# A change to a kernel

A Trainium2 kernel in raw Bass. Each change is traced through the code before it is run; then its result is given, and at the end why.

## The inputs

From the reference program:

~~~python
D_MODEL = 1024
BATCH = 1
SEQ = 512
DEPTH = 1
CHUNK = 64
N_BACK = 8
BAND = (N_BACK + 1) * CHUNK
N_HEADS = 8
HEAD_DIM = 64
ATTN_WIDTH = N_HEADS * HEAD_DIM
REL_CLIP = 256
SG_BLOCK = 128
SG_GROUPS = 4
SG_WIDTH = 512
SG_GROUP_DIM = SG_WIDTH // SG_GROUPS
IN_WIDTH = 3 * ATTN_WIDTH + 2 * SG_WIDTH + 2 * D_MODEL
N_EXPERTS = 32
TOP_K = 4
D_FF = D_MODEL
SWIGLU_LIMIT = 7.0
SWIGLU_ALPHA = 1.702
MOE_BLOCK = 128
EPS = 1e-6
kernel_name = "chunked_attn_gmlp_gated_moe_block"
_drawn_inputs = setup_inputs
def setup_inputs(seed: int = 0) -> dict:
    key = jax.random.key(seed)
    ks = jax.random.split(key, 24)
    f32 = jnp.float32
    def nrm(k, shape, scale):
        return jax.random.normal(k, shape, f32) * scale
    return {
        "x": nrm(ks[0], (BATCH, SEQ, D_MODEL), 1.0),
        "norm1_g": 1.0 + nrm(ks[1], (DEPTH, D_MODEL), 0.02),
        "w_in": nrm(ks[2], (DEPTH, D_MODEL, IN_WIDTH), D_MODEL ** -0.5),
        "q_norm_g": 1.0 + nrm(ks[3], (DEPTH, HEAD_DIM), 0.02),
        "k_norm_g": 1.0 + nrm(ks[4], (DEPTH, HEAD_DIM), 0.02),
        "rel_bias": nrm(ks[5], (DEPTH, N_HEADS, 2 * REL_CLIP + 1), 0.5),
        "sg_ln_g": 1.0 + nrm(ks[6], (DEPTH, SG_WIDTH), 0.02),
        "sg_ln_b": nrm(ks[7], (DEPTH, SG_WIDTH), 0.02),
        "sg_w": nrm(ks[8], (DEPTH, SG_GROUPS, SG_BLOCK, SG_BLOCK), SG_BLOCK ** -0.5),
        "sg_b": 1.0 + nrm(ks[9], (DEPTH, SG_GROUPS, SG_BLOCK), 0.02),
        "w_branch_a": nrm(ks[10], (DEPTH, ATTN_WIDTH, D_MODEL), ATTN_WIDTH ** -0.5),
        "w_branch_b": nrm(ks[11], (DEPTH, SG_WIDTH, D_MODEL), SG_WIDTH ** -0.5),
        "w_out": nrm(ks[12], (DEPTH, D_MODEL, D_MODEL), D_MODEL ** -0.5),
        "norm2_g": 1.0 + nrm(ks[13], (DEPTH, D_MODEL), 0.02),
        "router_w": nrm(ks[14], (DEPTH, D_MODEL, N_EXPERTS), D_MODEL ** -0.5),
        "router_b": nrm(ks[15], (DEPTH, N_EXPERTS), 0.01),
        "w_gate_up": nrm(ks[16], (DEPTH, N_EXPERTS, D_MODEL, 2 * D_FF), D_MODEL ** -0.5),
        "b_gate_up": nrm(ks[17], (DEPTH, N_EXPERTS, 2 * D_FF), 0.01),
        "w_down": nrm(ks[18], (DEPTH, N_EXPERTS, D_FF, D_MODEL), D_FF ** -0.5),
        "b_down": nrm(ks[19], (DEPTH, N_EXPERTS, D_MODEL), 0.01),
    }
def setup_inputs(seed=0):
    import zlib
    import numpy as np
    out = dict(_drawn_inputs(seed))
    spreads = {}
    factors = {'q_norm_g': 3.838,
     'k_norm_g': 4.602,
     'sg_ln_g': 2.678,
     'sg_ln_b': 8.988,
     'sg_b': 2.817,
     'b_gate_up': 8.0,
     'b_down': 8.0,
     'router_b': 3.766}
    for name, (base, spread) in spreads.items():
        noise = np.random.default_rng([zlib.crc32(name.encode()), seed]).standard_normal(out[name].shape)
        drawn = base * np.exp(spread * noise) if base else spread * noise
        out[name] = jnp.asarray(drawn.astype(out[name].dtype))
    for name, factor in factors.items():
        out[name] = (out[name] * factor).astype(out[name].dtype)
    return out
~~~

## The kernel

This version passes the check below. Parts that the changes do not touch are left out, as marked.

~~~python
from contextlib import ExitStack
import concourse.bass as bass
from concourse import mybir
ALU = mybir.AluOpType
ACT = mybir.ActivationFunctionType
AX_X = mybir.AxisListType.X
F32 = mybir.dt.float32
I32 = mybir.dt.int32
U32 = mybir.dt.uint32
P = 128
SLOTS = 12
CHUNK = 2048
REG = 2048
NEG = -1e30
def block_kernel(nc, x, norm1_g, w_in, q_norm_g, k_norm_g, rel_bias, sg_ln_g, sg_ln_b, sg_w, sg_b,
                 w_branch_a, w_branch_b, w_out, norm2_g, router_w, router_b,
                 w_gate_up, b_gate_up, w_down, b_down, out):
    _, S, D = x.shape
    H, REL = rel_bias.shape[1:]
    DH = q_norm_g.shape[1]
    G = sg_w.shape[1]
    SGW = sg_ln_g.shape[1]
    AW = H * DH
    E = router_w.shape[2]
    FF = w_down.shape[2]
    TOPK = 4
    CLIP = (REL - 1) // 2
    LIMIT, ALPHA, EPS = 7.0, 1.702, 1e-6
    T = S // P
# ... lines 30 to 36 stand in the diff
    UNITS = 8 + 4 + 8 + 8 + 4
    U_BASE, B_BASE, A_BASE, O_BASE = 8, 12, 20, 28
# ... lines 39 to 48 left out
    for kind, base, col in (("b", B_BASE, gb0), ("a", A_BASE, ga0)):
        for half in range(2):
# ... lines 51 to 73 left out
    h2_rows = nc.dram_tensor("h2_rows", (S, D), F32, kind="Internal").ap()
    rel_rows = nc.dram_tensor("rel_rows", (H, 5 * P), F32, kind="Internal").ap()
    gu_rows = w_gate_up.rearrange("l e k n -> (l e k) n")
    down_rows = w_down.rearrange("l e k n -> (l e k) n")
    out_rows = out.rearrange("b s d -> (b s) d")
    x_rows = x.rearrange("b s d -> (b s) d")
    with ExitStack() as ctx:
        def sb(name, shape, dt=F32):
            return ctx.enter_context(nc.sbuf_tensor(name, shape, dt))
        def sem(name):
            return ctx.enter_context(nc.semaphore(name))
        ring = sb("ring", [P, SLOTS, CHUNK])
        work = sb("work", [P, 13 * REG])
        def region(r, off, n):
            return work[:, r * REG + off:r * REG + off + n]
# ... lines 89 to 92 left out
        x2 = region(2, 0, 2 * REG).rearrange("p (t d) -> p t d", t=T)
# ... lines 94 to 98 left out
        relM = region(9, 0, 1024).rearrange("p (b n) -> p b n", b=2)
        srow = region(9, 1024, 1024).rearrange("p (b n) -> p b n", b=2)
# ... lines 101 to 107 stand in the diff
        ln_b = region(12, 512, 512)
# ... lines 109 to 118 left out
        TE = T * E
        logits, chosen, weight, hit, before, place_a = (
            rt[:, n * TE:(n + 1) * TE].rearrange("p (t e) -> p t e", t=T) for n in range(6))
# ... lines 122 to 134 left out
        col_code = rt[0:E, 1164:1165]
# ... lines 136 to 156 stand in the diff
        mean = sb("mean", [P, 8])
        smax = sb("smax", [P, 2])
        nmax = sb("nmax", [P, 2])
        ssum = sb("ssum", [P, 2])
        rsum = sb("rsum", [P, 2])
# ... lines 162 to 169 stand in the diff
        PJ = ctx.enter_context(nc.psum_tensor("PJ", [P, 2, 1024], F32))
        SBK = ctx.enter_context(nc.psum_tensor("SBK", [P, 2, 512], F32))
        TT = ctx.enter_context(nc.psum_tensor("TT", [P, 1024], F32))
        PT, PV = TT[:, 0:512], TT[:, 512:1024]
        YD = SBK[:, :, :].rearrange("p b n -> p (b n)")
        arrived = [sem(f"arrived{j}") for j in range(SLOTS)]
        x_in = [sem(f"x_in{t}") for t in range(T)]
        rows_in, bias_in, sgw_in, rel_in_s, ln_in = (sem(n) for n in
            ("rows_in", "bias_in", "sgw_in", "rel_in_s", "ln_in"))
        rel_stored, relM_in, x_again, late_in = (sem(n) for n in ("rel_stored", "relM_in", "x_again", "late_in"))
        pool_made = sem("pool_made")
# ... lines 181 to 183 left out
        bias_turned, bias_ready = sem("bias_turned"), sem("bias_ready")
# ... lines 185 to 199 left out
        x2_ready, x2_sq, x2_var, x2_std, h2_ready = (sem(n) for n in
            ("x2_ready", "x2_sq", "x2_var", "x2_std", "h2_ready"))
        h2_stored, out_stored = sem("h2_stored"), sem("out_stored")
        h2_turned, h2T_ready, logits_ready = sem("h2_turned"), sem("h2T_ready"), sem("logits_ready")
        top_ready, top_exp, chosen_ready, counted = (sem(n) for n in
            ("top_ready", "top_exp", "chosen_ready", "counted"))
        extra_cols, extra_base, extra_hot, extra_ready, routed = (sem(n) for n in
# ... lines 207 to 228 stand in the diff
            return eng.value_load(table[0:1, bass.ds(at, 1)], min_val=0, max_val=most)
        block = ctx.enter_context(nc.Block())
        @block.sync
        def _(sp):
            for t in range(T):
                sp.dma_start(xin[:, t, :], x_rows[t * P:(t + 1) * P, :]).then_inc(x_in[t], 16)
            for c, (kind, col, _) in enumerate(chunks):
                if c >= SLOTS:
                    sp.wait_ge(unit_ready, chunks[c - SLOTS][2])
                if kind == "in":
                    src, n = w_in[0, :, col:col + PAIRC], PAIRC
                elif kind == "o":
                    src, n = w_out[0, :, col:col + PAIRC], PAIRC
                else:
                    src, n = (w_branch_a if kind == "a" else w_branch_b)[0, :, col:col + 512], 512
                sp.dma_start(ring[:, slot(c), :].rearrange("p (k n) -> p k n", n=n),
# ... lines 245 to 251 stand in the diff
                if j < KD:
                    sp.dma_start(ring[:, j, :], gu_rows[bass.ds(e * D + j * P, P), :]).then_inc(arrived[j], 16)
# ... lines 254 to 257 left out
            for j in range(SLOTS):
                sp.wait_ge(unit_ready, chunks[DENSE - SLOTS + j][2])
                expert_chunk(0, j)
# ... lines 261 to 266 stand in the diff
                    used(i - 1, j)
                    expert_chunk(i, j)
            sp.wait_ge(routed, 1)
            n_extra = load(sp, NX_AT, EXTRA)
# ... lines 271 to 279 left out
        def _(pool):
            made = [0]
            def link(ins):
                made[0] += 1
                ins.then_inc(pool_made, 1)
                pool.wait_ge(pool_made, made[0])
# ... lines 286 to 298 left out
            nc.gpsimd.affine_select(out=sgw_rows, in_=sgw_rows, compare_op=ALU.is_ge, fill=0.0, base=0,
                                    pattern=[[0, G], [-1, P]], channel_multiplier=1).then_inc(sgw_masked, 1)
            pool.wait_ge(rel_stored, 16)
            pool.wait_ge(wT_ready, 1)
            for h in range(H):
                if h >= 2:
                    pool.wait_ge(smax_ready, T * (h - 1))
                src = bass.AP(rel_rows.tensor, h * 5 * P, [[1, P], [1, 4 * P]])
                pool.dma_start(relM[:, h % 2, :], src).then_inc(relM_in, 16)
# ... lines 308 to 348 stand in the diff
            with pool.Fori(1, E) as i:
                n, nn = load(pool, i + N_AT, S), load(pool, i + (N_AT + 1), S)
                gather(nn, i + 1)
                scatter(n, i)
# ... lines 353 to 374 stand in the diff
            def link(ins):
                made[0] += 1
                ins.then_inc(act_chain, 1)
                act.wait_ge(act_chain, made[0])
            act.dma_start(rows[0:KD, :], norm1_g.rearrange("l (k p) -> (l k) p", p=P)).then_inc(rows_in, 16)
            for r, g in ((KD, q_norm_g), (KD + 1, k_norm_g)):
                for half in range(2):
                    act.dma_start(rows[r:r + 1, half * DH:(half + 1) * DH], g[0:1, :]).then_inc(rows_in, 16)
            act.dma_start(sgw_rows, sg_w[0].rearrange("g t s -> t g s")).then_inc(sgw_in, 16)
# ... lines 384 to 391 stand in the diff
                if t:
# ... lines 393 to 396 left out
            link(nc.scalar.activation(rstd[:, 0:T], stat[:, 0:T], ACT.Sqrt, bias=eps[:, 0:1], scale=1.0 / D))
# ... lines 398 to 404 stand in the diff
            for u in range(4):
# ... lines 406 to 410 left out
                nc.scalar.activation(scratch, PJ[:, u % 2, :], ACT.Square).then_inc(qk_sq, 1)
# ... lines 412 to 477 left out
            nc.scalar.activation(rstd[:, 0:T], stat[:, 0:T], ACT.Sqrt, bias=eps[:, 0:1],
                                 scale=1.0 / D).then_inc(x2_std, 1)
            for t in range(T):
                act.wait_ge(h2_turned, t + 1)
                nc.scalar.activation(h2T[:, :, t * P:(t + 1) * P],
                                     PJ[:, t % 2, :].rearrange("p (k n) -> p k n", k=KD), ACT.Copy).then_inc(h2T_ready, 1)
            for t in range(T):
                act.wait_ge(top_ready, 1)
# ... lines 486 to 525 stand in the diff
        @block.vector
        def _(dve):
            made = [0]
            def link(ins):
                made[0] += 1
                ins.then_inc(dve_chain, 1)
                dve.wait_ge(dve_chain, made[0])
# ... lines 533 to 667 left out
                link(nc.vector.max_index(top_i[:, t, :], top[:, t, :], logits[:, t, :]))
# ... lines 669 to 675 stand in the diff
                if k == 0:
                    link(nc.vector.tensor_tensor(chosen, ie, idx, ALU.is_equal))
# ... lines 678 to 722 left out
            J = EXTRA + 1
            link(nc.vector.tensor_copy(table[0:1, XE_AT:XE_AT + J], SBK[0:1, 0, 16:16 + J]))
            link(nc.vector.tensor_copy(table[0:1, XB_AT:XB_AT + J], SBK[0:1, 0, 32:32 + J]))
# ... lines 726 to 806 stand in the diff
                    dve.nop()
        @block.tensor
        def _(pe):
            mm = nc.tensor.matmul
            def have(c):
                pe.wait_ge(arrived[slot(c)], 16 * uses(c))
            def wchunk(c, n):
                return ring[:, slot(c), :].rearrange("p (k n) -> p k n", n=n)
# ... lines 815 to 822 stand in the diff
            for g in range(G):
                last = nc.tensor.transpose(SBK[:, 1, g * P:(g + 1) * P], sgw_rows[:, g, :], ident[:])
            last.then_inc(sgw_turned, 1)
            for t in range(T):
# ... lines 827 to 829 left out
                for k in range(KD):
                    last = nc.tensor.transpose(PJ[:, t % 2, k * P:(k + 1) * P], xin[:, t, k * P:(k + 1) * P], ident[:])
# ... lines 832 to 979 left out
            J = EXTRA + 1
            for b in range(3):
                mm(SBK[0:1, 0, 16:16 + J], col_eb[:, 0:1], oh_x[:, b, :], start=(b == 0), stop=(b == 2))
            for b in range(3):
                for again in range(b + 1):
                    mm(SBK[0:1, 0, 32:32 + J], col_eb[:, 1:2], oh_x[:, b, :], start=(b == 0), stop=(b == 2 and again == b))
# ... lines 986 to 1076 stand in the diff
        'w_branch_a', 'w_branch_b', 'w_out', 'norm2_g', 'router_w', 'router_b',
        'w_gate_up', 'b_gate_up', 'w_down', 'b_down']
# ... lines 1079 to 1094 left out
~~~

## The check

Each version is built for the chip and then run in the instruction-level simulator with its race detector on. The run must end, and the outputs must be finite and agree with the reference within bounds. A version can fail by a data race, a semaphore race, a deadlock, NaN or inf, wrong values, a read of memory that it has not written, or a refusal by the build. The simulator fills memory that was never written with NaN and refuses most reads of bytes that still belong to an earlier tile.

## Change 1, to the kernel above

~~~diff
--- before.py
+++ after.py
@@ -30,7 +30,8 @@
     KD = D // P
     FT = FF // P
     HP = H // 2
-    SIZES = (64, 96, 128)
+    SIZES = {64: [(64, 0)], 96: [(64, 0), (32, 512)], 128: [(128, 0)]}
+    ROUNDS = {64: [(0, 0, 256), (0, 256, 256)], 96: [(0, 0, 512), (1, 0, 256)], 128: [(0, 0, 512), (0, 512, 512)]}
     EXTRA = S * TOPK // P - 1
     PAIRC = 256
     assert T == 4 and KD == 8 and FT == 8 and AW == 512 and SGW == 512 and DH == 64 and G == 4
@@ -101,7 +102,7 @@
         prow = region(10, 0, 1024).rearrange("p (b n) -> p b n", b=2)
         pcol = region(10, 1024, 1024).rearrange("p (b n) -> p b n", b=2)
         scratch = region(11, 0, 1024)
-        bias_rows = region(11, 1024, 768).rearrange("p (c n) -> p c n", c=6)
+        bias_rows = region(11, 1024, 512).rearrange("p (c n) -> p c n", c=4)
         gate = region(11, 0, 1024).rearrange("p (b n) -> p b n", b=2)
         gated = region(11, 1024, 512)
         ln_g = region(12, 0, 512)
@@ -136,21 +137,25 @@
         oh_x = rt[0:E, 1170:1170 + 3 * (EXTRA + 1)].rearrange("p (b j) -> p b j", b=3)
         xg = region(9, 0, 1024)
         yrow = region(9, 1024, 1024)
-        xT = region(10, 0, 1024).rearrange("p (k n) -> p k n", k=KD)
-        hh = region(10, 1024, 1024).rearrange("p (m n) -> p m n", m=FT)
-        eg = region(11, 0, 1024).rearrange("p (m n) -> p m n", m=FT)
-        eu = region(11, 1024, 1024).rearrange("p (m n) -> p m n", m=FT)
-        es = region(7, 0, 1024).rearrange("p (m n) -> p m n", m=FT)
-        iota_s = region(8, 0, 512)
-        onehot = region(8, 512, 512).rearrange("p (t n) -> p t n", t=T)
-        yT = region(8, 1024, 1024).rearrange("p (m n) -> p m n", m=KD)
+        xt = region(10, 0, 1024)
+        hh = region(10, 1024, 1024)
+        gs = region(11, 0, 1024)
+        us = region(11, 1024, 1024)
+        eg = region(7, 0, 1024)
+        eu = region(7, 1024, 1024)
+        es = region(6, 0, 1024)
+        slots_128 = region(8, 0, 512)
+        slots_64 = region(8, 512, P)
+        slots_32 = region(8, 640, P)
+        onehot = region(8, 1024, 1024).rearrange("p (b t n) -> p b t n", b=2, t=T)
+        wTe = region(6, 1024, 512)
+        bd_rows = region(1, 0, 1024)
         ident = sb("ident", [P, P])
         ones = sb("ones", [P, P])
         before_m = sb("before_m", [P, P])
         rows = sb("rows", [P, P])
         colT = sb("colT", [P, 10])
-        biasT = sb("biasT", [P, E * 2 * FT + E * KD])
-        bguT, bdT = biasT[:, 0:E * 2 * FT], biasT[:, E * 2 * FT:]
+        bguT = sb("bguT", [P, E * 2 * FT])
         eps = sb("eps", [P, 1])
         stat = sb("stat", [P, 16])
         rstd = sb("rstd", [P, 16])
@@ -162,8 +167,9 @@
         pos = sb("pos", [P, T, E + 1])
         vals = sb("vals", [P, T, E + 1, 2])
         val_e = sb("val_e", [P, T, 2])
-        plan_i = sb("plan_i", [P, 2], I32)
-        plan_w = sb("plan_w", [P, 2])
+        copy_no = sb("copy_no", [P, 2])
+        plan_i = sb("plan_i", [P, 4], I32)
+        plan_w = sb("plan_w", [P, 4])
         tokn = sb("tokn", [P, T])
         table = sb("table", [1, 80], I32)
         N_AT, XE_AT, XB_AT, NX_AT = 0, E + 1, E + 1 + EXTRA + 1, E + 1 + 2 * (EXTRA + 1)
@@ -207,22 +213,25 @@
             ("extra_cols", "extra_base", "extra_hot", "extra_ready", "routed"))
         hot_ready, plan_there, plan_ready = sem("hot_ready"), sem("plan_there"), sem("plan_ready")
         gathered, xg_turned, xT_ready = sem("gathered"), sem("xg_turned"), sem("xT_ready")
-        gu_ready, chunk_used, g_ready, s_ready, hh_ready = (sem(n) for n in
-            ("gu_ready", "chunk_used", "g_ready", "s_ready", "hh_ready"))
-        yd_ready, yT_ready, y_turned, y_ready, scattered = (sem(n) for n in
-            ("yd_ready", "yT_ready", "y_turned", "y_ready", "scattered"))
+        gu_ready, chunk_used, gs_ready, us_ready, turned, turned_read, g_ready, s_ready, hh_ready = (sem(n) for n in
+            ("gu_ready", "chunk_used", "gs_ready", "us_ready", "turned", "turned_read", "g_ready", "s_ready", "hh_ready"))
+        yd_ready, y_ready, scattered = (sem(n) for n in ("yd_ready", "y_ready", "scattered"))
+        weights_turned, wTe_ready, bd_in, bias_added, biased = (sem(n) for n in
+            ("weights_turned", "wTe_ready", "bd_in", "bias_added", "biased"))
         dve_chain, act_chain, pool_chain = sem("dve_chain"), sem("act_chain"), sem("pool_chain")
         def free_before(u):
             return u // 2
         def by_rows(eng, count, body):
-            with eng.If(count < SIZES[0] + 1):
-                body(SIZES[0])
+            with eng.If(count < 65):
+                body(64)
             with eng.Else():
-                with eng.If(count < SIZES[1] + 1):
-                    body(SIZES[1])
+                with eng.If(count < 97):
+                    body(96)
                 with eng.Else():
-                    body(SIZES[2])
+                    body(128)
                 eng.nop()
+        def folded(rows_, b):
+            return rows_.rearrange("s (j n) -> (s j) n", j=P // b)
         def settle(eng):
             eng.wait_ge(routed, 1)
         def load(eng, at, most):
@@ -245,7 +254,7 @@
                              src.rearrange("(k p) n -> p k n", p=P)).then_inc(arrived[slot(c)], 16)
             def used(i, j):
                 if j in (KD - 1, SLOTS - 1):
-                    sp.wait_ge(gu_ready if j < KD else yd_ready, i * 2 + 2)
+                    sp.wait_ge(gu_ready if j < KD else yd_ready, i + 1)
                 else:
                     sp.wait_ge(chunk_used, i * (SLOTS - 2) + (j + 1 if j < KD else j))
             def expert_chunk(e, j):
@@ -261,6 +270,8 @@
             for t in range(T):
                 sp.wait_ge(h2_ready, t + 1)
                 sp.dma_start(h2_rows[t * P:(t + 1) * P, :], h2[:, t, :]).then_inc(h2_stored, 16)
+            for t in range(T):
+                sp.wait_ge(biased, t + 1)
                 sp.dma_start(out_rows[t * P:(t + 1) * P, :], x2[:, t, :]).then_inc(out_stored, 16)
             with sp.Fori(1, E) as i:
                 for j in range(SLOTS):
@@ -308,41 +319,61 @@
                 pool.wait_ge(relM_in, 16 * (h + 1))
                 nc.gpsimd.memset(relM[0:64, h % 2, 0:64], NEG).then_inc(relM_ready, 1)
             pool.wait_ge(unit_ready, A_BASE)
-            link(nc.gpsimd.iota(iota_s, pattern=[[1, S]], base=0, channel_multiplier=0,
-                                allow_small_or_imprecise_dtypes=True))
+            for table_, base, pattern in ((slots_128, 0, [[1, S]]), (slots_64, 0, [[0, 2], [1, 64]]),
+                                          (slots_32, 64, [[0, 4], [1, 32]])):
+                link(nc.gpsimd.iota(table_, pattern=pattern, base=base, channel_multiplier=0,
+                                    allow_small_or_imprecise_dtypes=True))
+            link(nc.gpsimd.memset(region(8, 1024, 1024), 0.0))
+            for j in range(4):
+                link(nc.gpsimd.memset(copy_no[32 * j:32 * j + 32, 0:1], float(j // 2)))
+                link(nc.gpsimd.memset(copy_no[32 * j:32 * j + 32, 1:2], float(j)))
             pool.dma_start(g2, norm2_g[0:1, :].to_broadcast([P, D])).then_inc(late_in, 16)
             pool.dma_start(rw, router_w[0].rearrange("(k p) e -> p k e", p=P)).then_inc(late_in, 16)
             pool.wait_ge(unit_ready, O_BASE)
             for t in range(T):
                 pool.dma_start(x2[:, t, :], x_rows[t * P:(t + 1) * P, :]).then_inc(x_again, 16)
-            link(nc.gpsimd.memset(xg, 0.0))
             pool.wait_ge(unit_ready, UNITS)
             link(nc.gpsimd.iota(iota_e, pattern=[[1, E]], base=0, channel_multiplier=0,
                                 allow_small_or_imprecise_dtypes=True))
             pool.dma_start(rb_all, router_b[0:1, :].to_broadcast([P, E])).then_inc(late_in, 16)
+            pool.dma_start(bd_rows[0:E, :], b_down[0]).then_inc(bd_in, 16)
             pool.wait_ge(h2_stored, 16 * T)
-            pool.wait_ge(out_stored, 16 * T)
             pool.wait_ge(routed, 1)
             def gather(n, item, first=False):
-                def go(rows_):
-                    nc.gpsimd.indirect_dma_start(
-                        out=xg[0:rows_, :], out_offset=None, in_=h2_rows[:, :],
-                        in_offset=bass.IndirectOffsetOnAxis(ap=plan_i[0:rows_, 0:1], axis=0)).then_inc(gathered, 16)
+                def go(size):
+                    blocks = SIZES[size]
+                    for n_, (b, off) in enumerate(blocks):
+                        nc.gpsimd.indirect_dma_start(
+                            out=xg[:, off:off + D * b // P], out_offset=None, in_=folded(h2_rows, b),
+                            in_offset=bass.IndirectOffsetOnAxis(ap=plan_i[:, n_:n_ + 1], axis=0)) \
+                            .then_inc(gathered, 32 // len(blocks))
                 pool.wait_ge(plan_ready, item + 1)
                 if not first:
                     pool.wait_ge(xg_turned, item)
                 settle(pool)
-                by_rows(pool, n, go)
+                if n is None:
+                    go(P)
+                else:
+                    by_rows(pool, n, go)
             def scatter(n, item, first=False):
-                def go(rows_):
-                    nc.gpsimd.indirect_dma_start(
-                        out=out_rows[:, :], out_offset=bass.IndirectOffsetOnAxis(ap=plan_i[0:rows_, 1:2], axis=0),
-                        in_=yrow[0:rows_, :], in_offset=None, compute_op=ALU.add).then_inc(scattered, 16)
+                def go(size):
+                    blocks = SIZES[size]
+                    for n_, (b, off) in enumerate(blocks):
+                        nc.gpsimd.indirect_dma_start(
+                            out=folded(out_rows, b),
+                            out_offset=bass.IndirectOffsetOnAxis(ap=plan_i[:, 2 + n_:3 + n_], axis=0),
+                            in_=yrow[:, off:off + D * b // P], in_offset=None, compute_op=ALU.add) \
+                            .then_inc(scattered, 32 // len(blocks))
                 pool.wait_ge(y_ready, item + 1)
-                if not first:
-                    pool.wait_ge(scattered, item * 16)
+                if first:
+                    pool.wait_ge(out_stored, 16 * T)
+                else:
+                    pool.wait_ge(scattered, item * 32)
                 settle(pool)
-                by_rows(pool, n, go)
+                if n is None:
+                    go(P)
+                else:
+                    by_rows(pool, n, go)
             gather(load(pool, N_AT, S), 0, first=True)
             gather(load(pool, N_AT + 1, S), 1)
             scatter(load(pool, N_AT, S), 0, first=True)
@@ -353,22 +384,12 @@
             n_extra = load(pool, NX_AT, EXTRA)
             with pool.Fori(0, EXTRA) as b:
                 with pool.If(b < n_extra):
-                    pool.wait_ge(plan_ready, b + (E + 2))
-                    pool.wait_ge(xg_turned, b + (E + 1))
-                    settle(pool)
-                    nc.gpsimd.indirect_dma_start(
-                        out=xg, out_offset=None, in_=h2_rows[:, :],
-                        in_offset=bass.IndirectOffsetOnAxis(ap=plan_i[:, 0:1], axis=0)).then_inc(gathered, 16)
-                    pool.wait_ge(y_ready, b + (E + 1))
-                    pool.wait_ge(scattered, b * 16 + E * 16)
-                    settle(pool)
-                    nc.gpsimd.indirect_dma_start(
-                        out=out_rows[:, :], out_offset=bass.IndirectOffsetOnAxis(ap=plan_i[:, 1:2], axis=0),
-                        in_=yrow, in_offset=None, compute_op=ALU.add).then_inc(scattered, 16)
+                    gather(None, b + (E + 1))
+                    scatter(None, b + E)
                 with pool.Else():
                     pool.nop()
-            pool.wait_ge(gathered, n_extra * 16 + (E + 1) * 16)
-            pool.wait_ge(scattered, n_extra * 16 + E * 16)
+            pool.wait_ge(gathered, n_extra * 32 + (E + 1) * 32)
+            pool.wait_ge(scattered, n_extra * 32 + E * 32)
         @block.scalar
         def _(act):
             made = [0]
@@ -384,8 +405,6 @@
             act.dma_start(rel_in[0:H, :], rel_bias[0]).then_inc(rel_in_s, 16)
             act.dma_start(bias_rows[:, 0:4, :], b_gate_up.rearrange("l e (m p) -> (l e m) p", p=P)
                           .rearrange("(c r) p -> r c p", r=P)).then_inc(bias_in, 16)
-            act.dma_start(bias_rows[:, 4:6, :], b_down.rearrange("l e (m p) -> (l e m) p", p=P)
-                          .rearrange("(c r) p -> r c p", r=P)).then_inc(bias_in, 16)
             act.wait_ge(cols_ready, 1)
             for t in range(T):
                 act.wait_ge(x_in[t], 16)
@@ -398,7 +417,7 @@
             act.wait_ge(rel_ready, 1)
             act.dma_start(rel_rows[:, :], rel_out[0:H, :]).then_inc(rel_stored, 16)
             act.wait_ge(bias_turned, 1)
-            nc.scalar.activation(biasT[:], TT[:, 0:768], ACT.Copy).then_inc(bias_ready, 1)
+            nc.scalar.activation(bguT[:], TT[:, 0:512], ACT.Copy).then_inc(bias_ready, 1)
             act.wait_ge(sgw_turned, 1)
             act.wait_ge(ln_in, 48)
             nc.scalar.activation(wT, SBK[:, 1, :].rearrange("p (g n) -> p g n", g=G), ACT.Copy).then_inc(wT_ready, 1)
@@ -486,40 +505,52 @@
                 nc.scalar.activation(prob[:, t, :], top[:, t, 0:TOPK], ACT.Exp, bias=neg_t[:, t:t + 1],
                                      accum_out=psum_t[:, t:t + 1]).then_inc(top_exp, 1)
             act.wait_ge(routed, 1)
+            def gate_rows(item):
+                def go(size):
+                    for n_, (blk, c0, w) in enumerate(ROUNDS[size]):
+                        o = SIZES[size][blk][1] + c0
+                        if n_ == 0:
+                            act.wait_ge(gu_ready, item + 1)
+                        nc.scalar.activation(gs[:, o:o + w], PJ[:, 0, o:o + w], ACT.Copy).then_inc(gs_ready, 1)
+                    for n_, (blk, c0, w) in enumerate(ROUNDS[size]):
+                        o = SIZES[size][blk][1] + c0
+                        act.wait_ge(g_ready, item * 2 + (n_ + 1))
+                        nc.scalar.activation(es[:, o:o + w], eg[:, o:o + w], ACT.Sigmoid, scale=ALPHA).then_inc(s_ready, 1)
+                return go
             def turned_in(item):
-                act.wait_ge(xg_turned, item + 1)
-                nc.scalar.activation(xT, TT[:, :].rearrange("p (k n) -> p k n", k=KD), ACT.Copy).then_inc(xT_ready, 1)
-            def sigmoids(item):
-                def go(n):
-                    for half in range(2):
-                        ms = slice(4 * half, 4 * half + 4)
-                        act.wait_ge(g_ready, item * 2 + (half + 1))
-                        nc.scalar.activation(es[:, ms, 0:n], eg[:, ms, 0:n], ACT.Sigmoid,
-                                             scale=ALPHA).then_inc(s_ready, 1)
+                def go(size):
+                    w = {64: 512, 96: 768, 128: 1024}[size]
+                    act.wait_ge(xg_turned, item + 1)
+                    nc.scalar.activation(xt[:, 0:w], TT[:, 0:w], ACT.Copy).then_inc(xT_ready, 1)
                 return go
             def results(item, first=False):
-                def go(n):
-                    act.wait_ge(y_turned, item + 1)
+                def go(size):
+                    act.wait_ge(yd_ready, item + 1)
                     if not first:
-                        act.wait_ge(scattered, item * 16)
-                    nc.scalar.activation(yrow[0:n, :], TT[0:n, :], ACT.Copy,
-                                         scale=plan_w[0:n, 1:2]).then_inc(y_ready, 1)
+                        act.wait_ge(scattered, item * 32)
+                    for n_, (b, off) in enumerate(SIZES[size]):
+                        w = D * b // P
+                        last = nc.scalar.activation(yrow[:, off:off + w], YD[:, off:off + w], ACT.Copy,
+                                                    scale=plan_w[:, 2 + n_:3 + n_])
+                    last.then_inc(y_ready, 1)
                 return go
-            turned_in(0)
-            n0 = load(act, N_AT, S)
-            by_rows(act, n0, sigmoids(0))
-            turned_in(1)
+            n0, n1 = load(act, N_AT, S), load(act, N_AT + 1, S)
+            by_rows(act, n0, turned_in(0))
+            act.wait_ge(weights_turned, 1)
+            nc.scalar.activation(wTe[0:E, :], PJ[0:E, 0, 0:512], ACT.Copy).then_inc(wTe_ready, 1)
+            by_rows(act, n0, gate_rows(0))
+            by_rows(act, n1, turned_in(1))
             by_rows(act, n0, results(0, first=True))
             with act.Fori(1, E) as i:
-                n = load(act, i + N_AT, S)
-                by_rows(act, n, sigmoids(i))
-                turned_in(i + 1)
+                n, nn = load(act, i + N_AT, S), load(act, i + (N_AT + 1), S)
+                by_rows(act, n, gate_rows(i))
+                by_rows(act, nn, turned_in(i + 1))
                 by_rows(act, n, results(i))
             n_extra = load(act, NX_AT, EXTRA)
             with act.Fori(0, EXTRA) as b:
                 with act.If(b < n_extra):
-                    turned_in(b + (E + 1))
-                    sigmoids(b + E)(P)
+                    turned_in(b + (E + 1))(P)
+                    gate_rows(b + E)(P)
                     results(b + E)(P)
                 with act.Else():
                     act.nop()
@@ -669,7 +700,7 @@
             link(nc.vector.tensor_scalar(neg_t, top[:, :, 0], -1.0, None, ALU.mult))
             nc.vector.tensor_copy(top_f, top_i).then_inc(top_ready, 1)
             dve.wait_ge(top_ready, 1)
-            dve.wait_ge(pool_made, 9 - 1)
+            dve.wait_ge(pool_made, 18)
             for k in range(TOPK):
                 idx = top_f[:, :, k:k + 1].to_broadcast(bc)
                 ie = iota_e.unsqueeze(1).to_broadcast(bc)
@@ -726,81 +757,101 @@
             nc.vector.tensor_copy(table[0:1, NX_AT:NX_AT + 1], SBK[0:1, 0, 48:49]).then_inc(routed, 1)
             dve.wait_ge(routed, 1)
             BASE = made[0]
-            def plan(e, slots, item, base, at):
-                for t in range(T):
-                    dve_i = nc.vector.tensor_scalar(onehot[:, t, :], slots, pos[:, t, bass.ds(e, 1)], None, ALU.is_equal)
-                    dve_i.then_inc(hot_ready, 1)
+            def plan(e, size, item, base, at, slots=None):
+                blocks = SIZES[size]
+                for n_, (b, _) in enumerate(blocks):
+                    of_block = slots if slots is not None else {128: slots_128[:, 0:P], 64: slots_64, 32: slots_32}[b]
+                    for t in range(T):
+                        nc.vector.tensor_scalar(onehot[:, n_, t, :], of_block, pos[:, t, bass.ds(e, 1)], None,
+                                                ALU.is_equal)
                 nc.vector.tensor_copy(val_e[:, :, :], vals[:, :, bass.ds(e, 1), :].rearrange("p t o c -> p t (o c)")) \
                     .then_inc(hot_ready, 1)
                 dve.wait_ge(plan_there, item + 1)
-                nc.vector.tensor_copy(plan_w[:, 0:1], YD[:, 1:2]).then_inc(dve_chain, 1)
+                nc.vector.tensor_copy(plan_w[:, 0:2], YD[:, 0:4].rearrange("p (b c) -> p b c", c=2)[:, :, 1]) \
+                    .then_inc(dve_chain, 1)
                 dve.wait_ge(dve_chain, base + at + 1)
-                nc.vector.tensor_copy(plan_i[:, 0:1], YD[:, 0:1]).then_inc(plan_ready, 1)
+                if size == P:
+                    last = nc.vector.tensor_copy(plan_i[:, 0:1], YD[:, 0:1])
+                else:
+                    for n_, (b, _) in enumerate(blocks):
+                        last = nc.vector.tensor_scalar(plan_i[:, n_:n_ + 1], YD[:, 2 * n_:2 * n_ + 1], float(P // b),
+                                                       copy_no[:, n_:n_ + 1], ALU.mult, ALU.add)
+                last.then_inc(plan_ready, 1)
+            by_rows(dve, load(dve, N_AT, S), lambda size: plan(0, size, 0, BASE, 0))
+            for t in range(T):
+                dve.wait_ge(bias_added, t + 1)
+                nc.vector.tensor_tensor(x2[:, t, :], x2[:, t, :], PJ[:, t % 2, :], ALU.add).then_inc(biased, 1)
             def take_plan(item, base, at, first=False):
                 dve.wait_ge(plan_ready, item + 1)
                 if not first:
-                    dve.wait_ge(scattered, item * 16)
-                nc.vector.tensor_copy(plan_w[:, 1:2], plan_w[:, 0:1]).then_inc(dve_chain, 1)
-                nc.vector.tensor_copy(plan_i[:, 1:2], plan_i[:, 0:1]).then_inc(dve_chain, 1)
+                    dve.wait_ge(scattered, item * 32)
+                nc.vector.tensor_copy(plan_w[:, 2:4], plan_w[:, 0:2]).then_inc(dve_chain, 1)
+                nc.vector.tensor_copy(plan_i[:, 2:4], plan_i[:, 0:2]).then_inc(dve_chain, 1)
                 dve.wait_ge(dve_chain, base + at + 2)
             def finish(e, item, base, at):
-                def go(n):
+                def go(size):
                     c = at
                     def link_(ins):
                         nonlocal c
                         c += 1
                         ins.then_inc(dve_chain, 1)
                         dve.wait_ge(dve_chain, base + c)
-                    for half in range(2):
-                        ms = slice(4 * half, 4 * half + 4)
-                        g_ps = PJ[:, 0, 512 * half:512 * half + 512].rearrange("p (m n) -> p m n", m=4)[:, :, 0:n]
-                        u_ps = PJ[:, 1, 512 * half:512 * half + 512].rearrange("p (m n) -> p m n", m=4)[:, :, 0:n]
-                        bg = bguT[:, bass.ds(e * (2 * FT) + 4 * half, 4)].unsqueeze(2).to_broadcast([P, 4, n])
-                        bu = bguT[:, bass.ds(e * (2 * FT) + (FT + 4 * half), 4)].unsqueeze(2).to_broadcast([P, 4, n])
-                        dve.wait_ge(gu_ready, item * 2 + (half + 1))
-                        link_(nc.vector.tensor_tensor(eg[:, ms, 0:n], g_ps, bg, ALU.add))
-                        nc.vector.tensor_scalar(eg[:, ms, 0:n], eg[:, ms, 0:n], LIMIT, None, ALU.min).then_inc(g_ready, 1)
-                        link_(nc.vector.tensor_tensor(eu[:, ms, 0:n], u_ps, bu, ALU.add))
-                        link_(nc.vector.tensor_scalar(eu[:, ms, 0:n], eu[:, ms, 0:n], LIMIT, -LIMIT, ALU.min, ALU.max))
-                        dve.wait_ge(g_ready, item * 2 + (half + 1))
-                        link_(nc.vector.scalar_tensor_tensor(eu[:, ms, 0:n], eu[:, ms, 0:n], 1.0, eg[:, ms, 0:n],
-                                                             ALU.add, ALU.mult))
-                        dve.wait_ge(s_ready, item * 2 + (half + 1))
-                        nc.vector.tensor_tensor(hh[:, ms, 0:n], eu[:, ms, 0:n], es[:, ms, 0:n], ALU.mult).then_inc(hh_ready, 1)
-                    for half in range(2):
-                        ms = slice(4 * half, 4 * half + 4)
-                        y_ps = YD[:, 512 * half:512 * half + 512].rearrange("p (m n) -> p m n", m=4)[:, :, 0:n]
-                        bd = bdT[:, bass.ds(e * KD + 4 * half, 4)].unsqueeze(2).to_broadcast([P, 4, n])
-                        dve.wait_ge(yd_ready, item * 2 + (half + 1))
-                        nc.vector.tensor_tensor(yT[:, ms, 0:n], y_ps, bd, ALU.add).then_inc(yT_ready, 1)
-                    assert c - at == 8
+                    for n_, (blk, c0, w) in enumerate(ROUNDS[size]):
+                        o = SIZES[size][blk][1] + c0
+                        if n_ == 0:
+                            dve.wait_ge(gu_ready, item + 1)
+                        nc.vector.tensor_copy(us[:, o:o + w], PJ[:, 1, o:o + w]).then_inc(us_ready, 1)
+                    for n_, (blk, c0, w) in enumerate(ROUNDS[size]):
+                        b, off = SIZES[size][blk]
+                        o, J = off + c0, P // b
+                        C = FT // J
+                        def tiles(ap):
+                            return ap.rearrange("p (c j n) -> p c j n", j=J, n=b)
+                        def bias(which):
+                            cols = bguT[:, bass.ds(e * (2 * FT) + which * FT, FT)].rearrange("p (j c) -> p c j", c=C)
+                            return cols[:, c0 // P:(c0 + w) // P, :].unsqueeze(3).to_broadcast([P, w // P, J, b])
+                        g, u, s, h = (a[:, o:o + w] for a in (eg, eu, es, hh))
+                        dve.wait_ge(turned, item * 2 + (n_ + 1))
+                        link_(nc.vector.tensor_tensor(tiles(g), tiles(TT[:, o % 512:o % 512 + w]), bias(0), ALU.add))
+                        nc.vector.tensor_scalar(g, g, LIMIT, None, ALU.min).then_inc(g_ready, 1)
+                        nc.vector.tensor_tensor(tiles(u), tiles(TT[:, 512 + o % 512:512 + o % 512 + w]), bias(1),
+                                                ALU.add).then_inc(turned_read, 1)
+                        dve.wait_ge(turned_read, item * 2 + (n_ + 1))
+                        link_(nc.vector.tensor_scalar(u, u, LIMIT, -LIMIT, ALU.min, ALU.max))
+                        dve.wait_ge(g_ready, item * 2 + (n_ + 1))
+                        link_(nc.vector.scalar_tensor_tensor(u, u, 1.0, g, ALU.add, ALU.mult))
+                        dve.wait_ge(s_ready, item * 2 + (n_ + 1))
+                        nc.vector.tensor_tensor(h, u, s, ALU.mult).then_inc(hh_ready, 1)
+                    assert c - at == 6
                 return go
-            first_slots = iota_s[:, 0:P]
-            plan(0, first_slots, 0, BASE, 0)
-            take_plan(0, BASE, 1, first=True)
-            dve.wait_ge(gathered, 16)
-            plan(1, first_slots, 1, BASE, 3)
-            by_rows(dve, load(dve, N_AT, S), finish(0, 0, BASE, 4))
-            B1, STEP = BASE + 12, 11
+            n0 = load(dve, N_AT, S)
+            B0 = BASE + 1
+            take_plan(0, B0, 0, first=True)
+            dve.wait_ge(gathered, 32)
+            by_rows(dve, load(dve, N_AT + 1, S), lambda size: plan(1, size, 1, B0, 2))
+            by_rows(dve, n0, finish(0, 0, B0, 3))
+            STEP = 9
             with dve.Fori(1, E) as i:
-                base = i * STEP + (B1 - STEP)
+                base = i * STEP + B0
+                n, nn = load(dve, i + N_AT, S), load(dve, i + (N_AT + 1), S)
                 take_plan(i, base, 0)
-                dve.wait_ge(gathered, i * 16 + 16)
-                plan(i + 1, first_slots, i + 1, base, 2)
-                by_rows(dve, load(dve, i + N_AT, S), finish(i, i, base, 3))
-            B2 = B1 + (E - 1) * STEP
+                dve.wait_ge(gathered, i * 32 + 32)
+                settle(dve)
+                by_rows(dve, nn, lambda size: plan(i + 1, size, i + 1, base, 2))
+                by_rows(dve, n, finish(i, i, base, 3))
+            B2 = B0 + E * STEP
             n_extra = load(dve, NX_AT, EXTRA)
             with dve.Fori(0, EXTRA) as b:
                 with dve.If(b < n_extra):
                     e = load(dve, b + XE_AT, E - 1)
                     nb = load(dve, b + XB_AT, 3)
                     base = b * STEP + B2
-                    dve.wait_ge(scattered, b * 16 + E * 16)
-                    dve.wait_ge(gathered, b * 16 + (E + 1) * 16)
-                    plan(e, iota_s[:, bass.ds(nb * P, P)], b + (E + 1), base, 0)
+                    dve.wait_ge(scattered, b * 32 + E * 32)
+                    dve.wait_ge(gathered, b * 32 + (E + 1) * 32)
+                    plan(e, P, b + (E + 1), base, 0, slots=slots_128[:, bass.ds(nb * P, P)])
                     dve.wait_ge(plan_ready, b + (E + 2))
-                    nc.vector.tensor_copy(plan_w[:, 1:2], plan_w[:, 0:1]).then_inc(dve_chain, 1)
-                    nc.vector.tensor_copy(plan_i[:, 1:2], plan_i[:, 0:1]).then_inc(dve_chain, 1)
+                    nc.vector.tensor_copy(plan_w[:, 2:4], plan_w[:, 0:2]).then_inc(dve_chain, 1)
+                    nc.vector.tensor_copy(plan_i[:, 2:4], plan_i[:, 0:2]).then_inc(dve_chain, 1)
                     dve.wait_ge(dve_chain, base + 3)
                     finish(e, b + E, base, 3)(P)
                 with dve.Else():
@@ -815,8 +866,8 @@
             pe.wait_ge(pool_made, 5)
             pe.wait_ge(rows_in, 16 * 5)
             nc.tensor.transpose(SBK[:, 0, 0:KD + 2], rows[0:KD + 2, :], ident[0:KD + 2, 0:KD + 2]).then_inc(cols_turned, 1)
-            pe.wait_ge(bias_in, 32)
-            for c in range(6):
+            pe.wait_ge(bias_in, 16)
+            for c in range(4):
                 last = nc.tensor.transpose(TT[:, c * P:(c + 1) * P], bias_rows[:, c, :], ident[:])
             last.then_inc(bias_turned, 1)
             pe.wait_ge(sgw_masked, 1)
@@ -986,91 +1037,117 @@
             mm(SBK[0:1, 0, 48:49], col_eb[:, 1:2], col_nb, start=True, stop=True).then_inc(extra_ready, 1)
             pe.wait_ge(routed, 1)
             def plan(item):
-                pe.wait_ge(hot_ready, item * (T + 1) + (T + 1))
-                for t in range(T):
-                    last = mm(YD[:, 0:2], onehot[:, t, :], val_e[:, t, :], start=(t == 0), stop=(t == T - 1))
+                pe.wait_ge(hot_ready, item + 1)
+                for n_ in range(2):
+                    for t in range(T):
+                        last = mm(YD[:, 2 * n_:2 * n_ + 2], onehot[:, n_, t, :], val_e[:, t, :], start=(t == 0),
+                                  stop=(t == T - 1))
                 last.then_inc(plan_there, 1)
             def turn_in(item):
-                pe.wait_ge(gathered, item * 16 + 16)
-                for k in range(KD):
-                    last = nc.tensor.transpose(TT[:, k * P:(k + 1) * P], xg[:, k * P:(k + 1) * P], ident[:])
-                last.then_inc(xg_turned, 1)
+                def go(size):
+                    pe.wait_ge(gathered, item * 32 + 32)
+                    for b, off in SIZES[size]:
+                        for c in range(KD * b // P):
+                            at = slice(off + c * P, off + (c + 1) * P)
+                            last = nc.tensor.transpose(TT[:, at], xg[:, at], ident[:])
+                    last.then_inc(xg_turned, 1)
+                return go
             def arrived_in(j, item):
                 pe.wait_ge(arrived[j], item * 16 + 16 * (SLOT_USES[j] + 1))
-            def up(item, j, n):
+            def multiply(dst, lhs, b, off, tile, w, first, last_):
+                J = P // b
+                W, C = D // J, KD // J
+                j_in, c = divmod(tile, C)
+                for col in range(0, W, 512):
+                    for j in range(J):
+                        n = min(W, 512)
+                        ins = mm(dst[j * b:(j + 1) * b, off + col:off + col + n],
+                                 lhs[:, off + c * P + j_in * b:off + c * P + (j_in + 1) * b],
+                                 w[:, j * W + col:j * W + col + n], start=first, stop=last_)
+                return ins
+            def up(item, j, size):
                 arrived_in(j, item)
-                order = [(w, m) for half in range(2) for w in range(2) for m in range(4 * half, 4 * half + 4)]
-                for w, m in order:
-                    last = mm(PJ[:, w, m * P:m * P + n], ring[:, j, (w * FT + m) * P:(w * FT + m + 1) * P], xT[:, j, 0:n],
-                              start=(j == 0 and m % 4 == 0), stop=(j == KD - 1), skip_group_check=True)
-                    if j == KD - 1 and w == 1 and m == 3:
-                        last.then_inc(gu_ready, 1)
-                if j == KD - 1:
-                    last.then_inc(gu_ready, 1)
-                else:
-                    last.then_inc(chunk_used, 1)
+                for b, off in SIZES[size]:
+                    for w in range(2):
+                        last = multiply(PJ[:, w, :], xt, b, off, j, ring[:, j, w * FF:(w + 1) * FF], j == 0, j == KD - 1)
+                last.then_inc(gu_ready if j == KD - 1 else chunk_used, 1)
             def first_up(item):
-                def go(n):
+                def go(size):
                     pe.wait_ge(xT_ready, item + 1)
-                    up(item, 0, n)
+                    up(item, 0, size)
                 return go
             def rest_up(item):
-                def go(n):
+                def go(size):
                     for j in range(1, KD):
-                        up(item, j, n)
+                        up(item, j, size)
+                    for n_, (blk, c0, w) in enumerate(ROUNDS[size]):
+                        o = SIZES[size][blk][1] + c0
+                        pe.wait_ge(gs_ready, item * 2 + (n_ + 1))
+                        pe.wait_ge(us_ready, item * 2 + (n_ + 1))
+                        if n_ and size != 64:
+                            pe.wait_ge(turned_read, item * 2 + n_)
+                        for half, src in enumerate((gs, us)):
+                            for c in range(0, w, P):
+                                to = 512 * half + o % 512 + c
+                                last = nc.tensor.transpose(TT[:, to:to + P], src[:, o + c:o + c + P], ident[:])
+                        last.then_inc(turned, 1)
                 return go
-            def down(item):
-                def go(n):
-                    for j in range(KD, SLOTS):
+            def down(item, js):
+                def go(size):
+                    for j in js:
                         arrived_in(j, item)
-                        if j % 2 == 0:
-                            pe.wait_ge(hh_ready, item * 2 + (1 + (j - KD) // 2))
-                        f = 2 * (j - KD)
-                        for m in range(KD):
+                        for n_, (b, off) in enumerate(SIZES[size]):
+                            if (n_, j) in {64: [(0, 8), (0, 9)], 96: [(0, 8), (1, 8)], 128: [(0, 8), (0, 10)]}[size]:
+                                second = (n_, j) != (0, 8)
+                                pe.wait_ge(hh_ready, item * 2 + (2 if second else 1))
                             for c in range(2):
-                                last = mm(YD[:, m * P:m * P + n],
-                                          ring[:, j, c * D + m * P:c * D + (m + 1) * P], hh[:, f + c, 0:n],
-                                          start=(f + c == 0 and m % 4 == 0), stop=(f + c == FT - 1),
-                                          skip_group_check=True)
-                            if j == SLOTS - 1 and m % 4 == 3:
-                                last.then_inc(yd_ready, 1)
-                        if j < SLOTS - 1:
-                            last.then_inc(chunk_used, 1)
-                    for m in range(KD):
-                        if m % 4 == 0:
-                            pe.wait_ge(yT_ready, item * 2 + (1 + m // 4))
-                            settle(pe)
-                        last = nc.tensor.transpose(TT[0:n, m * P:(m + 1) * P], yT[:, m, 0:n], ident[:])
-                    last.then_inc(y_turned, 1)
+                                f = 2 * (j - KD) + c
+                                last = multiply(YD, hh, b, off, f, ring[:, j, c * D:(c + 1) * D], f == 0, f == FT - 1)
+                        last.then_inc(yd_ready if j == SLOTS - 1 else chunk_used, 1)
                 return go
+            def item_tail(item, n, nn):
+                by_rows(pe, n, down(item, (8, 9)))
+                pe.wait_ge(turned_read, item * 2 + 2)
+                by_rows(pe, nn, turn_in(item + 1))
+                by_rows(pe, n, down(item, (10, 11)))
+            n0, n1 = load(pe, N_AT, S), load(pe, N_AT + 1, S)
             plan(0)
-            turn_in(0)
-            n0 = load(pe, N_AT, S)
+            for t in range(T):
+                last = nc.tensor.transpose(PJ[0:E, 0, t * P:(t + 1) * P], weight[:, t, :], ident[:])
+            last.then_inc(weights_turned, 1)
+            by_rows(pe, n0, turn_in(0))
+            pe.wait_ge(wTe_ready, 1)
+            pe.wait_ge(bd_in, 16)
+            for t in range(T):
+                if t >= 2:
+                    pe.wait_ge(biased, t - 1)
+                for c in range(2):
+                    last = mm(PJ[:, t % 2, c * 512:(c + 1) * 512], wTe[0:E, t * P:(t + 1) * P],
+                              bd_rows[0:E, c * 512:(c + 1) * 512], start=True, stop=True)
+                last.then_inc(bias_added, 1)
+            pe.wait_ge(biased, T)
             by_rows(pe, n0, first_up(0))
             plan(1)
             by_rows(pe, n0, rest_up(0))
-            turn_in(1)
-            pe.wait_ge(xT_ready, 2)
-            by_rows(pe, n0, down(0))
+            item_tail(0, n0, n1)
             with pe.Fori(1, E) as i:
-                n = load(pe, i + N_AT, S)
+                n, nn = load(pe, i + N_AT, S), load(pe, i + (N_AT + 1), S)
                 by_rows(pe, n, first_up(i))
+                pe.wait_ge(y_ready, i)
                 plan(i + 1)
                 by_rows(pe, n, rest_up(i))
-                pe.wait_ge(y_ready, i)
-                turn_in(i + 1)
-                pe.wait_ge(xT_ready, i + 2)
-                by_rows(pe, n, down(i))
+                item_tail(i, n, nn)
             n_extra = load(pe, NX_AT, EXTRA)
             with pe.Fori(0, EXTRA) as b:
                 with pe.If(b < n_extra):
+                    pe.wait_ge(y_ready, b + E)
                     plan(b + (E + 1))
-                    pe.wait_ge(y_ready, b + E)
-                    turn_in(b + (E + 1))
+                    turn_in(b + (E + 1))(P)
+                    first_up_b = b + E
                     pe.wait_ge(xT_ready, b + (E + 2))
-                    for j in range(KD):
-                        up(b + E, j, P)
-                    down(b + E)(P)
+                    up(first_up_b, 0, P)
+                    rest_up(first_up_b)(P)
+                    down(first_up_b, (8, 9, 10, 11))(P)
                 with pe.Else():
                     pe.nop()
 _INS = ['x', 'norm1_g', 'w_in', 'q_norm_g', 'k_norm_g', 'rel_bias', 'sg_ln_g', 'sg_ln_b', 'sg_w', 'sg_b',
~~~

### Trace

1. Hunks in order.
- `SIZES`/`ROUNDS` become block tables.
- `bias_rows` shrinks to 4 chunks.
- New regions `xt`, `gs`, `us`, `eg`, `eu`, `es`, `slots_*`, a two-block `onehot`, `wTe`, `bd_rows`; `bguT` replaces `biasT`.
- `copy_no`; `plan_i` and `plan_w` get 4 columns.
- New semaphores; `folded`.
- SP: `used` waits `i + 1`; the `out_rows` stores wait on `biased`.
- Pool: more links, folded gather/scatter adding 32 per item, `xg` memset removed.
- ACT: the `b_down` load is dropped; `gate_rows`, `turned_in`, `results`, the `wTe` copy.
- DVE: `pool_made` 18, new `plan`/`finish`, the `x2` bias add, `STEP = 9`.
- PE: `multiply` on partition tiles, transposes of `gs`/`us` into `TT`, `item_tail`, bias matmuls into `PJ`.

2. Does `pool_made` 18 match? The printed Pool hunk held three links (`iota_s`, `xg` memset, `iota_e`) and the old wait was 8. PE waits `pool_made, 5`, so 5 + 3 = 8. The new code has 3 iotas, 1 memset, 8 `copy_no` memsets and `iota_e`: 5 + 13 = 18. The wait covers `slots_*`, the `onehot` zeroing and `copy_no`.

3. Chain and DMA counts.
- `plan(0)` waits BASE+1 = `B0`; `take_plan(0,B0,0)` waits B0+2; `plan(1)` waits B0+3.
- `finish` links 3 per round over 2 rounds and reaches B0+9. Trip i starts at `i*9 + B0`, and `B2 = B0 + 32*9` follows trip 31.
- Gather and scatter add 32 (one block) or 16+16 (two blocks). Every wait is for a whole item, and the next gather issues only after `xg_turned >= item`.
- `chunk_used` gets 7 + 3 = 10 = `SLOTS - 2` per item; `gu_ready` and `yd_ready` get one each, matching `i + 1`.

4. Is unwritten memory read? `plan` on PE always reads both `onehot` blocks, and the memset zeroes them first. `plan_i[:, 1]` is written only at size 96, yet `take_plan` copies `plan_i[:, 0:2]`. If expert 0 is not size 96, an unwritten int32 word is copied. It is used as an index only at size 96, after being rewritten. Whether line ranges left out initialise `plan_i` is not printed. The earlier writers of regions 1 and 6 are also left out.

5. PSUM start flags. The Trainium skill, "PSUM — Partial Sum Buffer", says a first matmul clears written-bits over the whole bank in the quadrants it writes.
- Size 64: J=2, W=512. Outputs on partitions 0-63 and 64-127 lie in different quadrants of one bank.
- Size 96: the second block has `off` 512 (next bank) and four separate quadrants.
- Size 128: columns 0 and 512 are separate banks.
- The two `plan` groups run one after the other, so the second start follows the first group's last add.

No open group is cleared.

6. Operands and layout. Matmul outputs start at 0/32/64/96 with N ≤ 512. Each DVE `tensor_tensor` has at most one PSUM input. Partition `j*b+s` holds row `tok*J + j`, which matches `copy_no` (`j//2` for block 0, `j` for block 1). `multiply` reads tile `j_in*C + c` at column `c*P + j_in*b`, the place the transpose puts it. `bias` uses `(j c)` in the same way.

7. Does `turn_in(item+1)` overwrite `TT` under a reader? `pe.wait_ge(turned_read, item * 2 + 2)` covers DVE's last `TT` read. The `g` add before it is linked. The `rest_up` transposes follow `xT_ready >= item+1` from `first_up`, so ACT's copy out of `TT` has finished.

8. Size 64, second round of `rest_up`. The wait is `if n_ and size != 64: pe.wait_ge(turned_read, ...)`, so size 64 skips it.
- Round 0 (o=0, w=256) writes `TT[:, 0:256]` and `TT[:, 512:768]`, then `turned` reaches 2i+1.
- DVE then reads those same ranges.
- Round 1 (o=256) waits only for `gs_ready` and `us_ready` ≥ 2i+2, which ACT and DVE raise before any `TT` read. PE writes `TT[:, 256:512]` and `TT[:, 768:1024]` on all 128 partitions.

`TT` is 1024 fp32, so two banks: columns 0-511 and 512-1023. PE's round-1 writes share both banks and all quadrants with DVE's round-0 reads. The Trainium skill, "PSUM — Partial Sum Buffer", states that a TensorE write and a VectorE read in one bank and quadrant collide even on disjoint columns. No line orders this pair. Expected load is 512·4/32 = 64 tokens per expert, so about half the experts take size 64.

9. Size 96, first round. PE waits `gs_ready`/`us_ready` ≥ 1 and writes `TT` only. ACT and DVE meanwhile read `PJ[:,0]` and `PJ[:,1]`, which are separate banks with one engine each. Round 1 has the `turned_read` wait.

10. Is `xt` rewritten under PE? Where `item_tail` issues `turn_in(item+1)`, `turned_in(item+1)` waits `xg_turned >= item+2`, raised by a transpose issued after all `up(item)` matmuls. The Trainium skill, "TensorE: Matmul & The Clock Gate", states that matmuls complete in program order, so the `xt` reads are done.

11. `YD` and `plan`.
- `plan(i+1)` on PE writes `YD[:, 0:4]` after `y_ready >= i`, so `results(i-1)` has finished reading.
- `down(i)` overwrites it after `hh_ready`, which DVE raises after its `plan` reads with links in between.
- `plan(1)` on PE waits `hot_ready >= 2`, raised after `take_plan(0)` waited `plan_ready >= 1`.
- `plan(0)` on PE writes bank 0 of `SBK` after `routed`.

Each pair has its wait.

12. Same-engine neighbours. The `onehot` writes no longer increment; only the `val_e` copy raises `hot_ready`, and PE reads `onehot` on that alone. The VectorE queue is strict FIFO, but the Trainium skill does not say in so many words that a later instruction's increment covers earlier writes. This stays a lesser doubt of the same kind. `results` at size 96 relies on the same pattern.

13. Bias path.
- The `PJ[0:E, 0]` transposes come before `weights_turned`, the ACT copy raises `wTe_ready`, and only then do the bias matmuls write `PJ[:, 0]`.
- For t=2 the wait is `biased >= 1`; for t=3 it is `biased >= 2`.
- `first_up(0)` waits `biased >= T`.
- The `x2` stores wait on `biased`, and the first scatter waits `out_stored >= 64`.
- `wTe` spans region 6 at 1024..1535, clear of `es` at 0..1023.

Is there a cycle? `wTe` waits on `turned_in(0)`, which needs `gather(0)`, `h2_stored` and `plan_ready`, none of which depends on `biased`.

14. Weighing. Counts, layouts and start flags agree. The unordered PE write against DVE reads in both `TT` banks (step 8) is present for every expert with at most 64 tokens, which the inputs make near certain within the first items. The copy of the `plan_i` column (step 4) comes earlier, but it reads an unwritten word only if expert 0 is not size 96. The forecast is a data race, reported as a PSUM bank conflict on `TT`.

Verdict before the run: it fails with a data race (chance of passing: 30 in 100).

### Result

The version failed with a data race.

~~~text
PsumBankConflict: PSUM bank conflict (core 0): DVE READ(TT) and the earlier PE WRITE(TT) both use PSUM bank 6, partitions 0-31, and nothing orders them: the earlier instruction is PE instruction #1222 and engine DVE is only synchronized with PE instructions through #1220.
Prior Instruction I-4691 :  PE Matmult out=[dt.float32@TT_set+384:[[1024, 128], [1, 128]]] in=[dt.float32@ident_set:[[128, 128], [1, 128]], dt.float32@work_set+22912:[[26624, 128], [1, 128]]] start_tensor_calc=True stop_tensor_calc=True is_transpose=True tile_size=(128, 128) tile_position=(0, 0) 
Current Instruction I-2422 : DVE TensorTensor out=[dt.float32@work_set+14336:[[26624, 128], [1, 256]]] in=[dt.float32@TT_set:[[1024, 128], [1, 256]], dt.float32@bguT_set:R[DVE_tmp_2427][[512, 128], [1, 2], [4, 2], [0, 64]]] op=AluOpType.add  update:S[dve_chain]++1
~~~

## Trying a fix

Step 8 found this fault. PE instruction #1222, a transpose to `TT` column 384, belongs to size 64's second round; DVE's `TensorTensor` reads columns 0 to 255 of bank 6 and is synchronized with PE only through #1220. This repair supplies the skipped `turned_read` wait.

~~~diff
--- before.py
+++ after.py
@@ -1085,5 +1085,5 @@
                         pe.wait_ge(gs_ready, item * 2 + (n_ + 1))
                         pe.wait_ge(us_ready, item * 2 + (n_ + 1))
-                        if n_ and size != 64:
+                        if n_:
                             pe.wait_ge(turned_read, item * 2 + n_)
                         for half, src in enumerate((gs, us)):
~~~

With `n_` equal to 1, PE now waits for `turned_read` at `item * 2 + 1`. DVE raises it on the `u` add, after the linked `g` add, so both reads of `TT` are over before the second round writes. DVE's first round needs nothing from PE's second, so no cycle arises. Sizes 96 and 128 keep their wait. The main risk is a fault in later items or in the extra loop that this early stop hid. Chance of passing: 82 in 100.

The patched version passed the check.

The run confirms that the `turned_read` wait at size 64 closes the reported conflict, and no later fault appears in the check; the patched version was not run on a chip. It cures the fault. It gives up the overlap of PE's second-round transposes with DVE's first-round reads of `TT` at size 64. Placing each round's `gs` and `us` columns in a bank of its own, in `rest_up` and `finish`, would also separate them.

## Why change 1 failed

The rule comes from the Trainium skill, "PSUM — Partial Sum Buffer": a TensorE write and a VectorE read in one bank and quadrant collide even on disjoint columns. Before the change DVE read `g_ps` and `u_ps` straight from `PJ`, and each half of 512 columns was a bank of its own, so PE could fill the second half meanwhile.

A chip would be harmed where the accesses overlap: status 1004, mostly wrong reads (not run).

The trace in hindsight. Step 8 decided it: the skipped wait, the column ranges and the bank rule all recount correctly.

Step 2's base of 5 early links rests on left-out lines; the sum 5 + 13 = 18 holds, and the patched version keeps 18. Step 4 left open whether left-out lines initialise `plan_i`; the patched version keeps the `plan_i[:, 0:2]` copy, and the check does not refuse it. Step 12's doubt, `hot_ready` raised by the `val_e` copy alone, also stands unchanged in the patched version: the check accepts it, which settles nothing about the chip.

To carry over. When a change skips a semaphore wait because two rounds use disjoint PSUM columns, convert the column ranges to banks (512 fp32 each), and check that, unless something else orders them, accesses by two different engines, such as the PE write of one round and the DVE read of the other, share no bank in the same quadrant.
